# A change to a kernel

A Trainium2 kernel in Tile. Each change is traced through the code before it is run; then its result is given, and at the end why.

## The inputs

From the reference program:

~~~python
D_MODEL = 2048
BATCH = 1
SEQ = 256
DEPTH = 2
HEAD_DIM = 128
ATTN_WIDTH = D_MODEL // 2
N_Q_HEADS = ATTN_WIDTH // HEAD_DIM
N_KV_HEADS = N_Q_HEADS // 4
KV_WIDTH = N_KV_HEADS * HEAD_DIM
CONV_WIDTH = D_MODEL // 4
CONV_KERNEL = 31
SGU_WIDTH = D_MODEL // 4
SGU_HEAD_DIM = 128
SGU_HEADS = SGU_WIDTH // SGU_HEAD_DIM
CHUNK = 128
MIX_WIDTH = ATTN_WIDTH + CONV_WIDTH + SGU_WIDTH
IN_WIDTH = ATTN_WIDTH + 2 * KV_WIDTH + 2 * CONV_WIDTH + 2 * SGU_WIDTH
WINDOW = 128
BLOCK = 128
ROPE_THETA = 500000.0
ROT_DIM = HEAD_DIM // 4
D_FF = ((8 * D_MODEL // 3 + 255) // 256) * 256
EPS = 1e-6
kernel_name = "hybrid_parallel_groups_encoder"
_first_inputs = setup_inputs
_narrow_inputs = setup_inputs
~~~

The reference program's inputs, by name, type and shape:

~~~text
x: float32 [1, 256, 2048]
mix_norm_g: float32 [2, 2048]
w_in: float32 [2, 2048, 3584]
sink: float32 [2, 8]
conv_dw_w: float32 [2, 31, 512]
conv_dw_b: float32 [2, 512]
conv_ln_g: float32 [2, 512]
conv_ln_b: float32 [2, 512]
sgu_ln_g: float32 [2, 512]
sgu_ln_b: float32 [2, 512]
sgu_w: float32 [2, 4, 128, 128]
sgu_b: float32 [2, 4, 128]
w_out: float32 [2, 2048, 2048]
ffn_norm_g: float32 [2, 2048]
w_gate: float32 [2, 2048, 5632]
w_up: float32 [2, 2048, 5632]
w_down: float32 [2, 5632, 2048]
final_norm_g: float32 [2048]
~~~

## The kernel

This version passes the check below.

~~~python
import math
from contextlib import ExitStack
import numpy as np
import concourse.bass as bass
import concourse.tile as tile
from concourse import mybir
from concourse._compat import with_exitstack
F32 = mybir.dt.float32
F32R = mybir.dt.float32r
AF = mybir.ActivationFunctionType
ALU = mybir.AluOpType
AX = mybir.AxisListType
PSUM = bass.MemoryType.PSUM
P = 128
D = 2048
S = 256
DEPTH = 2
KT = D // P
NQ, NKV = 8, 2
FF = 5632
FT = FF // P
TAPS = 31
HALO = TAPS // 2
EPS = 1e-6
NEG = -3.0e38
SCALE = 1.0 / math.sqrt(128.0)
CH = 2048
HC = CH // 2
OFF_Q, OFF_K, OFF_V, OFF_CA, OFF_CG, OFF_U, OFF_VS = 0, 1024, 1280, 1536, 2048, 2560, 3072
MIX_FIRST = [0, 1, 2, 3, 4, 5, 6, 7, 12, 13, 14, 15]
MIX_CONV = [8, 9, 10, 11]
N_EARLY = 8
CONV_LATER = 1200
OUT_REST = [(late, m) for i in range(8) for late, m in ((0, 8 + i), (1, i))]
THIRDS = [(0, 16), (16, 16), (32, 12)]
C_G1, C_G2, C_GF = 0, 32, 64
C_L = 80
L_W, L_B, L_CG, L_CB, L_SINK, L_N = 0, 124, 128, 132, 136, 144
C_N = C_L + DEPTH * L_N
T_ID, T_MASK, T_COS, T_SIN, T_N = 0, 128, 640, 896, 1152
class Weights:
    AHEAD = 3
    def __init__(self, nc, w, raw_pool, split_pool):
        self.nc, self.w = nc, w
        self.n = w.shape[0]
        self.raw_pool, self.split_pool = raw_pool, split_pool
        self.raw, self.parts = {}, {}
        self.loaded = self.split_done = 0
        self.cur, self.off = -1, HC
    def load(self, pieces=1):
        i = self.loaded
        if i >= self.n:
            return
        t = self.raw_pool.tile([P, CH], F32, tag="raw", name=f"raw{i}")
        for k in range(pieces):
            c = slice(k * CH // pieces, (k + 1) * CH // pieces)
            self.nc.sync.dma_start(t[:, c], self.w[i, :, c])
        self.raw[i] = t
        self.loaded += 1
    def split(self, pieces=1):
        i = self.split_done
        if i >= 2 * self.n:
            return
        r = self.raw[i // 2][:, i % 2 * HC:(i % 2 + 1) * HC]
        h = self.split_pool.tile([P, HC], F32R, tag="wh", name=f"wh{i}")
        lo = self.split_pool.tile([P, HC], F32R, tag="wl", name=f"wl{i}")
        for k in range(pieces):
            c = slice(k * HC // pieces, (k + 1) * HC // pieces)
            self.nc.scalar.copy(out=h[:, c], in_=r[:, c])
            self.nc.vector.tensor_tensor(
                out=lo[:, c], in0=r[:, c], in1=h[:, c].bitcast(F32), op=ALU.subtract
            )
        self.parts[i] = (h, lo)
        self.split_done += 1
        if i % 2 == 1:
            self.raw.pop(i // 2)
            self.load()
    def take(self, n):
        if self.off == HC:
            self.parts.pop(self.cur, None)
            self.cur += 1
            self.off = 0
            while self.split_done <= min(self.cur + self.AHEAD, 2 * self.n - 1):
                self.split()
        h, lo = self.parts[self.cur]
        c = slice(self.off, self.off + n)
        self.off += n
        return h[:, c], lo[:, c]
@with_exitstack
def encoder_kernel(
    ctx: ExitStack,
    tc: tile.TileContext,
    xT: bass.AP,
    w: bass.AP,
    cst: bass.AP,
    lrow: bass.AP,
    tab: bass.AP,
    out: bass.AP,
):
    nc = tc.nc
    consts = ctx.enter_context(tc.tile_pool(name="consts", bufs=1))
    acts = ctx.enter_context(tc.tile_pool(name="acts", bufs=1))
    raw_pool = ctx.enter_context(tc.tile_pool(name="raw", bufs=3))
    split_pool = ctx.enter_context(tc.tile_pool(name="split", bufs=4))
    tmp = ctx.enter_context(tc.tile_pool(name="tmp", bufs=2))
    ps = ctx.enter_context(tc.tile_pool(name="ps", bufs=4, space=PSUM))
    pm = ctx.enter_context(tc.tile_pool(name="pm", bufs=3, space=PSUM))
    W = Weights(nc, w, raw_pool, split_pool)
    cs = consts.tile([P, C_N], F32, name="cs")
    tb = consts.tile([P, T_N], F32, name="tb")
    ones = consts.tile([P, P], F32, name="ones")
    eps = consts.tile([P, 1], F32, name="eps")
    mhalf = consts.tile([P, 2], F32, name="mhalf")
    zero = consts.tile([P, 1], F32, name="zero")
    nc.vector.memset(ones, 1.0)
    nc.vector.memset(eps, EPS)
    nc.vector.memset(mhalf, -0.5)
    nc.vector.memset(zero, 0.0)
    ident = tb[:, T_ID:T_ID + P]
    x = [acts.tile([P, S], F32, name=f"x{k}") for k in range(KT)]
    xs = [acts.tile([P, 2 * S], F32R, name=f"xs{k}") for k in range(KT)]
    hm = [acts.tile([P, 2, 2 * S], F32R, name=f"hm{k}") for k in range(KT // 2)]
    nc.sync.dma_start(cs, cst)
    nc.sync.dma_start(x[0], xT[:, 0, :])
    nc.sync.dma_start(x[1], xT[:, 1, :])
    W.load(pieces=4)
    for k in range(2, KT):
        nc.sync.dma_start(x[k], xT[:, k, :])
        if k in (5, 11):
            W.load()
    nc.sync.dma_start(tb, tab)
    def lcol(l, c, n=1):
        o = C_L + l * L_N + c
        return cs[:, o:o + n]
    def hm_part(i, part):
        return hm[i // 2][:, i % 2, part * S:(part + 1) * S]
    def hilo(dst_hi, dst_lo, src):
        nc.scalar.copy(out=dst_hi, in_=src)
        nc.vector.tensor_tensor(
            out=dst_lo, in0=src, in1=dst_hi.bitcast(F32), op=ALU.subtract
        )
    class Sums:
        def __init__(self, name):
            self.acc = tmp.tile([P, S], F32, tag="sqacc", name=f"sqacc_{name}")
            self.n = 0
        def add(self, k):
            if self.n == 0:
                nc.scalar.activation(self.acc, x[k], AF.Square)
            else:
                q = tmp.tile([P, S], F32, tag="sq", name="sq")
                nc.scalar.activation(q, x[k], AF.Square)
                nc.vector.tensor_tensor(out=self.acc, in0=self.acc, in1=q, op=ALU.add)
            self.n += 1
    def feed(k, gcol, sums):
        g = cs[:, gcol + k:gcol + k + 1]
        nc.scalar.activation(xs[k][:, :S], x[k], AF.Copy, scale=g)
        nc.vector.scalar_tensor_tensor(
            out=xs[k][:, S:], in0=x[k], scalar=g, in1=xs[k][:, :S].bitcast(F32),
            op0=ALU.mult, op1=ALU.subtract,
        )
        sums.add(k)
    def rstd_col(sq, n, name, own=""):
        pc = pm.tile([P, 512], F32, tag="pm" + own, name=f"pc_{name}", bufs=1 if own else 3)
        for t in range(2):
            nc.tensor.matmul(
                pc[:, t:t + 1], sq[:, t * P:(t + 1) * P], ones[:, 0:1], start=True, stop=True
            )
        c0 = tmp.tile([P, 2], F32, tag="c0" + own, name=f"c0_{name}")
        nc.vector.tensor_scalar(
            out=c0, in0=pc[:, 0:2], scalar1=1.0 / n, scalar2=EPS, op0=ALU.mult, op1=ALU.add
        )
        c1 = tmp.tile([P, 2], F32, tag="c1" + own, name=f"c1_{name}", bufs=3)
        nc.gpsimd.tensor_tensor(out=c1, in0=c0, in1=mhalf, op=ALU.pow)
        dg = tmp.tile([P, 2, P], F32, tag="dg" + own, name=f"dg_{name}", bufs=1)
        for t in range(2):
            nc.vector.tensor_scalar(
                out=dg[:, t, :], in0=ident, scalar1=c1[:, t:t + 1], scalar2=None, op0=ALU.mult
            )
        return c1, dg
    def rstd_bc(dg, name, own=""):
        pb = pm.tile([P, 512], F32, tag="pm" + own, name=f"pb_{name}", bufs=1 if own else 3)
        nc.tensor.matmul(
            pb[:, :S], ones, dg.rearrange("p a b -> p (a b)"), start=True, stop=True
        )
        r = tmp.tile([P, S], F32, tag="rbc" + own, name=f"rbc_{name}", bufs=1 if own else 2)
        nc.scalar.copy(out=r, in_=pb[:, :S])
        return r
    def norm(sums, name):
        col, dg = rstd_col(sums.acc, D, name)
        return col, rstd_bc(dg, name)
    def three(acc, wh, wl, xh, xl, first, last):
        nc.tensor.matmul(acc, wh, xh, start=first, stop=False)
        nc.tensor.matmul(acc, wh, xl, start=False, stop=False)
        nc.tensor.matmul(acc, wl, xh, start=False, stop=last)
    def xs_part(k, part):
        return xs[k][:, part * S:(part + 1) * S]
    def proj(kts, part, g):
        accs = [ps.tile([P, 512], F32, tag="ps", name=f"acc{i}") for i in range(g)]
        for i, k in enumerate(kts):
            wh, wl = W.take(g * P)
            for j in range(g):
                c = slice(j * P, (j + 1) * P)
                three(accs[j][:, :S], wh[:, c], wl[:, c], part(k, 0), part(k, 1),
                      i == 0, i == len(kts) - 1)
        return accs
    def proj_tok(width, g):
        accs = [ps.tile([P, 512], F32, tag="ps", name=f"acct{i}") for i in range(2)]
        for k in range(KT):
            wh, wl = W.take(width)
            for t in range(2):
                xh = xs[k][:, t * P:(t + 1) * P]
                xl = xs[k][:, S + t * P:S + (t + 1) * P]
                a = accs[t][:, :width]
                nc.tensor.matmul(a, xh, wh, start=(k == 0), stop=False)
                nc.tensor.matmul(a, xh, wl, start=False, stop=False)
                nc.tensor.matmul(a, xl, wh, start=False, stop=(k == KT - 1))
        return accs
    SWAP = [i + 16 if i < 16 else i - 16 for i in range(32)]
    def rope(t):
        sw = tmp.tile([32, 2, S], F32, tag="sw", name="sw", bufs=1)
        nc.vector.stream_shuffle(sw, t[:32], SWAP)
        cos = tb[:32, T_COS:T_COS + S].unsqueeze(1).to_broadcast([32, 2, S])
        sin = tb[:32, T_SIN:T_SIN + S].unsqueeze(1).to_broadcast([32, 2, S])
        nc.vector.tensor_tensor(out=sw, in0=sw, in1=sin, op=ALU.mult)
        nc.vector.tensor_tensor(out=t[:32], in0=t[:32], in1=cos, op=ALU.mult)
        nc.vector.tensor_tensor(out=t[:32], in0=t[:32], in1=sw, op=ALU.add)
    def scores(l, p, t, qT, kT, sc):
        g = p // 2
        pS = pm.tile([P, 2, S], F32, tag="pm", name="pS")
        for hh in range(2):
            nc.tensor.matmul(
                pS[:, hh, :], qT[:, hh, t * P:(t + 1) * P], kT[:, g, :], start=True, stop=True
            )
        sm = tmp.tile([P, 2, S + 1], F32, tag="sm", name="sm", bufs=4)
        mask = tb[:, T_MASK + t * S:T_MASK + (t + 1) * S].unsqueeze(1).to_broadcast([P, 2, S])
        nc.vector.scalar_tensor_tensor(
            out=sm[:, :, :S], in0=pS, scalar=sc[:, t:t + 1], in1=mask, op0=ALU.mult, op1=ALU.add
        )
        nc.vector.tensor_copy(sm[:, :, S], lcol(l, L_SINK + 2 * p, 2))
        nm = tmp.tile([P, 2], F32, tag="nm", name="nm", bufs=4)
        nc.vector.tensor_reduce(out=nm, in_=sm, axis=AX.X, op=ALU.max, negate=True)
        den = tmp.tile([P, 2], F32, tag="den", name="den", bufs=4)
        for hh in range(2):
            nc.scalar.activation(
                sm[:, hh, :], sm[:, hh, :], AF.Exp, bias=nm[:, hh:hh + 1],
                accum_out=den[:, hh:hh + 1],
            )
        rd = tmp.tile([P, 2], F32, tag="rd", name="rd", bufs=4)
        nc.vector.reciprocal(rd, den)
        for hh in range(2):
            nc.scalar.activation(
                sm[:, hh, :S], sm[:, hh, :S], AF.Copy, scale=rd[:, hh:hh + 1]
            )
        return sm
    def mix_values(p, t, sm, v):
        g = p // 2
        pT = pm.tile([P, 4, P], F32, tag="pm", name="pT")
        for hh in range(2):
            for kt in range(2):
                nc.tensor.transpose(
                    pT[:, 2 * hh + kt, :], sm[:, hh, kt * P:(kt + 1) * P], ident
                )
        pts = tmp.tile([P, 4, P], F32, tag="pts", name="pts")
        nc.scalar.copy(out=pts, in_=pT)
        po = pm.tile([P, 4, P], F32, tag="pm", name="po")
        for hh in range(2):
            for kt in range(2):
                nc.tensor.matmul(
                    po[:, hh, :], v[:, kt, g * P:(g + 1) * P], pts[:, 2 * hh + kt, :],
                    start=(kt == 0), stop=(kt == 1),
                )
        hilo(
            hm[p][:, :, t * P:(t + 1) * P], hm[p][:, :, S + t * P:S + (t + 1) * P], po[:, :2, :]
        )
    def glu(acc_a, acc_g, bc, cp):
        zg = tmp.tile([P, S], F32, tag="z", name="zg")
        nc.vector.tensor_tensor(out=zg, in0=acc_g[:, :S], in1=bc, op=ALU.mult)
        sg = tmp.tile([P, S], F32, tag="z2", name="sg")
        nc.scalar.activation(sg, zg, AF.Sigmoid)
        za = tmp.tile([P, S], F32, tag="z", name="za")
        nc.vector.tensor_tensor(out=za, in0=acc_a[:, :S], in1=bc, op=ALU.mult)
        nc.vector.tensor_tensor(out=cp[:, HALO:HALO + S], in0=za, in1=sg, op=ALU.mult)
    def conv_pair(l, pair, cpads, ys):
        for t in range(TAPS):
            for c in pair:
                cp, y, wt = cpads[c], ys[c], lcol(l, L_W + c * TAPS + t)
                if t == 0:
                    nc.vector.tensor_scalar(
                        out=y, in0=cp[:, 0:S], scalar1=wt, scalar2=lcol(l, L_B + c),
                        op0=ALU.mult, op1=ALU.add,
                    )
                else:
                    nc.vector.scalar_tensor_tensor(
                        out=y, in0=cp[:, t:t + S], scalar=wt, in1=y,
                        op0=ALU.mult, op1=ALU.add,
                    )
    def conv_norm(l, ys):
        s = tmp.tile([P, S], F32, tag="cs", name="csum", bufs=1)
        nc.vector.tensor_tensor(out=s, in0=ys[0], in1=ys[1], op=ALU.add)
        nc.vector.tensor_tensor(out=s, in0=s, in1=ys[2], op=ALU.add)
        nc.vector.tensor_tensor(out=s, in0=s, in1=ys[3], op=ALU.add)
        pmean = pm.tile([P, 512], F32, tag="pmc", name="pmean", bufs=1)
        nc.tensor.matmul(pmean[:, :S], ones, s, start=True, stop=True)
        mean = tmp.tile([P, S], F32, tag="cz", name="mean", bufs=1)
        nc.scalar.mul(mean, pmean[:, :S], 1.0 / 512)
        s2 = tmp.tile([P, S], F32, tag="cs", name="csq", bufs=1)
        for c in range(4):
            nc.vector.tensor_tensor(out=ys[c], in0=ys[c], in1=mean, op=ALU.subtract)
            if c == 0:
                nc.scalar.activation(s2, ys[c], AF.Square)
            else:
                q = tmp.tile([P, S], F32, tag="csq", name="cq", bufs=1)
                nc.scalar.activation(q, ys[c], AF.Square)
                nc.vector.tensor_tensor(out=s2, in0=s2, in1=q, op=ALU.add)
        _, dg = rstd_col(s2, 512, "cv", "c")
        r = rstd_bc(dg, "cv", "c")
        for c in range(4):
            nc.vector.tensor_tensor(out=ys[c], in0=ys[c], in1=r, op=ALU.mult)
            nc.scalar.activation(
                ys[c], ys[c], AF.Silu, bias=lcol(l, L_CB + c), scale=lcol(l, L_CG + c)
            )
            hilo(hm_part(8 + c, 0), hm_part(8 + c, 1), ys[c])
    def sgu_v(l, t, acc, rc, lr):
        vg = tmp.tile([P, 512], F32, tag="vg", name="vg")
        nc.scalar.activation(vg, acc, AF.Gelu, scale=rc[:, t:t + 1])
        st = tmp.tile([P, 6], F32, tag="bst", name="bst")
        nc.vector.bn_stats(out=st, in_=vg)
        mv = tmp.tile([P, 2], F32, tag="bmv", name="bmv")
        nc.vector.bn_aggr(out=mv, in_=st)
        ve = tmp.tile([P, 1], F32, tag="bve", name="bve")
        nc.vector.tensor_scalar(out=ve, in0=mv[:, 1:2], scalar1=EPS, scalar2=None, op0=ALU.add)
        rs = tmp.tile([P, 1], F32, tag="brs", name="brs")
        nc.gpsimd.tensor_tensor(out=rs, in0=ve, in1=mhalf[:, 0:1], op=ALU.pow)
        nc.vector.scalar_tensor_tensor(
            out=vg, in0=vg, scalar=mv[:, 0:1], in1=lr[:, 0:512], op0=ALU.subtract, op1=ALU.mult
        )
        nc.vector.scalar_tensor_tensor(
            out=vg, in0=vg, scalar=rs, in1=lr[:, 512:1024], op0=ALU.mult, op1=ALU.add
        )
        return vg
    def sgu_mix(vn, lr, spb):
        for h in range(4):
            psp = pm.tile([P, 4, P], F32, tag="pm", name="psp")
            for t in range(2):
                nc.tensor.matmul(
                    psp[:, t, :], vn[t][:, h * P:(h + 1) * P],
                    lr[:, 1536 + h * P:1536 + (h + 1) * P], start=True, stop=True,
                )
            bs = lr[:, 1024 + h * P:1024 + (h + 1) * P].unsqueeze(1).to_broadcast([P, 2, P])
            nc.vector.tensor_tensor(
                out=spb[h].rearrange("p (a b) -> p a b", a=2), in0=psp[:, :2, :], in1=bs,
                op=ALU.add,
            )
    def sgu_u(h, acc, bc, spb):
        z = tmp.tile([P, S], F32, tag="z", name="zu")
        nc.vector.tensor_tensor(out=z, in0=acc[:, :S], in1=bc, op=ALU.mult)
        ug = tmp.tile([P, S], F32, tag="z2", name="ug")
        nc.scalar.activation(ug, z, AF.Gelu)
        m = tmp.tile([P, S], F32, tag="z", name="mu")
        nc.vector.tensor_tensor(out=m, in0=ug, in1=spb[h], op=ALU.mult)
        hilo(hm_part(12 + h, 0), hm_part(12 + h, 1), m)
    W.split(pieces=2)
    sums = Sums("in")
    for k in range(KT):
        feed(k, C_G1, sums)
        if k % 4 == 1 and k < 10:
            W.split()
    for l in range(DEPTH):
        rc, bc = norm(sums, f"a{l}")
        lr = consts.tile([P, 2048], F32, tag="lr", name=f"lr{l}")
        nc.sync.dma_start(lr, lrow[l])
        cpads = [tmp.tile([P, S + 2 * HALO], F32, tag="cpad", name=f"cpad{c}", bufs=4)
                 for c in range(4)]
        ys = [tmp.tile([P, S], F32, tag="cy", name=f"cy{c}", bufs=4) for c in range(4)]
        for c in range(4):
            nc.gpsimd.memset(cpads[c][:, :HALO], 0.0)
            nc.gpsimd.memset(cpads[c][:, HALO + S:], 0.0)
        accs = proj(range(KT), xs_part, 4)
        for c in range(2):
            glu(accs[c], accs[2 + c], bc, cpads[c])
        with tc.high_priority(offset=-CONV_LATER):
            conv_pair(l, (0, 1), cpads, ys)
        sc = tmp.tile([P, 2], F32, tag="sc", name="sc")
        nc.vector.tensor_scalar(out=sc, in0=rc, scalar1=SCALE, scalar2=None, op0=ALU.mult)
        for c in range(2, 4):
            a = proj(range(KT), xs_part, 1)[0]
            g = proj(range(KT), xs_part, 1)[0]
            glu(a, g, bc, cpads[c])
        with tc.high_priority(offset=-CONV_LATER):
            conv_pair(l, (2, 3), cpads, ys)
            conv_norm(l, ys)
        kT = tmp.tile([P, 2, S], F32, tag="kT", name="kT", bufs=1)
        for g in range(2):
            a = proj(range(KT), xs_part, 1)[0]
            nc.vector.tensor_tensor(out=kT[:, g, :], in0=a[:, :S], in1=bc, op=ALU.mult)
        rope(kT)
        v = tmp.tile([P, 2, S], F32, tag="v", name="v", bufs=1)
        va = proj_tok(256, 1)
        for t in range(2):
            nc.scalar.activation(v[:, t, :], va[t][:, :S], AF.Copy, scale=rc[:, t:t + 1])
        before = []
        for p in range(4):
            qT = tmp.tile([P, 2, S], F32, tag="qT", name="qT", bufs=2)
            for hh in range(2):
                a = proj(range(KT), xs_part, 1)[0]
                nc.scalar.copy(out=qT[:, hh, :], in_=a[:, :S])
            rope(qT)
            now = [(p, t, scores(l, p, t, qT, kT, sc), v) for t in range(2)]
            for args in before:
                mix_values(*args)
            before = now
        for args in before:
            mix_values(*args)
        va = proj_tok(512, 1)
        vn = [sgu_v(l, t, va[t], rc, lr) for t in range(2)]
        spb = [tmp.tile([P, S], F32, tag="spb", name=f"spb{h}", bufs=4) for h in range(4)]
        sgu_mix(vn, lr, spb)
        for h in range(4):
            sgu_u(h, proj(range(KT), xs_part, 1)[0], bc, spb)
        sums = Sums(f"f{l}")
        def residual(m, a):
            nc.vector.tensor_tensor(out=x[m], in0=x[m], in1=a[:, :S], op=ALU.add)
        def finish(m, kts):
            residual(m, proj(kts, hm_part, 1)[0])
            feed(m, C_G2 + l * KT, sums)
        for m, a in enumerate(proj(MIX_FIRST, hm_part, 4)):
            residual(m, a)
        for m in range(4, N_EARLY):
            residual(m, proj(MIX_FIRST, hm_part, 1)[0])
        for kind, m in OUT_REST:
            finish(m, MIX_CONV if kind else MIX_FIRST + MIX_CONV)
        _, bc2 = norm(sums, f"b{l}")
        last_layer = l == DEPTH - 1
        sums = Sums(f"n{l}")
        for f0, fn in THIRDS:
            for j in range(fn):
                ag = proj(range(KT), xs_part, 1)[0]
                au = proj(range(KT), xs_part, 1)[0]
                z = tmp.tile([P, S], F32, tag="z", name="zf")
                nc.vector.tensor_tensor(out=z, in0=ag[:, :S], in1=bc2, op=ALU.mult)
                sg = tmp.tile([P, S], F32, tag="z2", name="sf")
                nc.scalar.activation(sg, z, AF.Silu)
                u = tmp.tile([P, S], F32, tag="z", name="uf")
                nc.vector.tensor_tensor(out=u, in0=au[:, :S], in1=bc2, op=ALU.mult)
                h = tmp.tile([P, S], F32, tag="z", name="hf")
                nc.vector.tensor_tensor(out=h, in0=u, in1=sg, op=ALU.mult)
                hilo(hm_part(j, 0), hm_part(j, 1), h)
            for m in range(KT):
                a = proj(range(fn), hm_part, 1)[0]
                nc.vector.tensor_tensor(out=x[m], in0=x[m], in1=a[:, :S], op=ALU.add)
                if f0 + fn == FT:
                    if last_layer:
                        sums.add(m)
                        nc.scalar.activation(
                            x[m], x[m], AF.Copy, scale=cs[:, C_GF + m:C_GF + m + 1]
                        )
                    else:
                        feed(m, C_G1 + (l + 1) * KT, sums)
    _, r = norm(sums, "fin")
    for k in range(KT):
        nc.vector.tensor_tensor(out=x[k], in0=x[k], in1=r, op=ALU.mult)
        nc.sync.dma_start(out[:, k, :], x[k])
def _pack_weights(w_in, w_out, w_gate, w_up, w_down):
    total = DEPTH * (w_in.shape[1] * w_in.shape[2] + D * D + 3 * D * FF)
    chunks = np.empty((total // (P * CH), P, CH), np.float32)
    pos = [0]
    def put(m, kts, col, g):
        n = len(kts) * g
        rows = m.reshape(-1, P, m.shape[1])
        seg = rows[list(kts), :, col:col + g].transpose(1, 0, 2).reshape(P, n)
        done = 0
        while done < n:
            c, o = divmod(pos[0], CH)
            k = min(n - done, CH - o)
            chunks[c, :, o:o + k] = seg[:, done:done + k]
            done += k
            pos[0] += k
    full = range(KT)
    for l in range(DEPTH):
        wi = w_in[l]
        first = np.concatenate(
            [wi[:, OFF_CA:OFF_CA + 256], wi[:, OFF_CG:OFF_CG + 256]], axis=1
        )
        put(first, full, 0, 512)
        for c in range(2, 4):
            put(wi, full, OFF_CA + c * P, P)
            put(wi, full, OFF_CG + c * P, P)
        for g in range(NKV):
            put(wi, full, OFF_K + g * P, P)
        put(wi, full, OFF_V, 256)
        for h in range(NQ):
            put(wi, full, OFF_Q + h * P, P)
        put(wi, full, OFF_VS, 512)
        for h in range(4):
            put(wi, full, OFF_U + h * P, P)
        put(w_out[l], MIX_FIRST, 0, 512)
        for m in range(4, N_EARLY):
            put(w_out[l], MIX_FIRST, m * P, P)
        for late, m in OUT_REST:
            put(w_out[l], MIX_CONV if late else MIX_FIRST + MIX_CONV, m * P, P)
        for f0, fn in THIRDS:
            for j in range(f0, f0 + fn):
                put(w_gate[l], full, j * P, P)
                put(w_up[l], full, j * P, P)
            for m in range(KT):
                put(w_down[l], range(f0, f0 + fn), m * P, P)
    assert pos[0] == chunks.shape[0] * CH
    return chunks
def _tables():
    tab = np.zeros((P, T_N), np.float32)
    tab[:, T_ID:T_ID + P] = np.eye(P, dtype=np.float32)
    q = np.arange(S)[:, None]
    k = np.arange(S)[None, :]
    mask = np.where(np.abs(q - k) <= 128, 0.0, NEG).astype(np.float32)
    tab[:, T_MASK:T_MASK + S] = mask[:P]
    tab[:, T_MASK + S:T_MASK + 2 * S] = mask[P:]
    pos = np.arange(S, dtype=np.float32)
    inv = np.float32(500000.0) ** (-np.arange(0, 32, 2, dtype=np.float32) / np.float32(32))
    ang = inv[:, None].astype(np.float32) * pos[None, :]
    tab[:16, T_COS:T_COS + S] = np.cos(ang)
    tab[16:32, T_COS:T_COS + S] = np.cos(ang)
    tab[:16, T_SIN:T_SIN + S] = -np.sin(ang)
    tab[16:32, T_SIN:T_SIN + S] = np.sin(ang)
    return tab
def _rows(a):
    return np.broadcast_to(a.reshape(1, -1), (P, a.size))
def kernel(**inputs):
    import concourse.bacc as _bacc
    from concourse.bass_utils import run_bass_kernel_spmd as _run
    a = {k: np.asarray(v) for k, v in inputs.items()}
    cst = np.empty((P, C_N), np.float32)
    lrow = np.empty((DEPTH, P, 2048), np.float32)
    cst[:, C_GF:C_GF + KT] = a["final_norm_g"].reshape(KT, P).T
    for l in range(DEPTH):
        cst[:, C_G1 + l * KT:C_G1 + (l + 1) * KT] = a["mix_norm_g"][l].reshape(KT, P).T
        cst[:, C_G2 + l * KT:C_G2 + (l + 1) * KT] = a["ffn_norm_g"][l].reshape(KT, P).T
        o = C_L + l * L_N
        cw = a["conv_dw_w"][l].reshape(TAPS, 4, P).transpose(2, 1, 0)
        cst[:, o + L_W:o + L_W + 4 * TAPS] = cw.reshape(P, 4 * TAPS)
        cst[:, o + L_B:o + L_B + 4] = a["conv_dw_b"][l].reshape(4, P).T
        cst[:, o + L_CG:o + L_CG + 4] = a["conv_ln_g"][l].reshape(4, P).T
        cst[:, o + L_CB:o + L_CB + 4] = a["conv_ln_b"][l].reshape(4, P).T
        cst[:, o + L_SINK:o + L_SINK + 8] = _rows(a["sink"][l])
        lrow[l, :, 0:512] = _rows(a["sgu_ln_g"][l])
        lrow[l, :, 512:1024] = _rows(a["sgu_ln_b"][l])
        lrow[l, :, 1024:1536] = _rows(a["sgu_b"][l])
        lrow[l, :, 1536:2048] = a["sgu_w"][l].transpose(2, 0, 1).reshape(P, 512)
    arrays = {
        "xT": np.ascontiguousarray(a["x"].reshape(S, KT, P).transpose(2, 1, 0)),
        "w": _pack_weights(a["w_in"], a["w_out"], a["w_gate"], a["w_up"], a["w_down"]),
        "cst": cst,
        "lrow": lrow,
        "tab": _tables(),
    }
    nc = _bacc.Bacc("TRN2", target_bir_lowering=False, num_devices=1)
    args = [
        nc.dram_tensor(k, v.shape, mybir.dt.from_np(v.dtype), kind="ExternalInput").ap()
        for k, v in arrays.items()
    ]
    args.append(nc.dram_tensor("out", (P, KT, S), F32, kind="ExternalOutput").ap())
    with tile.TileContext(nc, schedule_with_timeline_sim=True) as tc:
        encoder_kernel(tc, *args)
    r = _run(nc, [arrays], core_ids=[0])
    got = r.results[0]["out"]
    return np.ascontiguousarray(got.transpose(2, 1, 0).reshape(1, S, D))
~~~

## The check

Each version is built for the chip and then run in the instruction-level simulator with its race detector on. The run must end, and the outputs must be finite and agree with the reference within bounds. A version can fail by a data race, a semaphore race, a deadlock, NaN or inf, wrong values, a read of memory that it has not written, or a refusal by the build. The simulator fills memory that was never written with NaN and refuses most reads of bytes that still belong to an earlier tile. Tile gives a tile its slot at its first write; tiles of one tag take their slots in the order in which the code first writes them, while other ready work may be reordered; a deadlock over slots is found when the kernel is built.

## Change 1, to the kernel above

~~~diff
--- before.py
+++ after.py
@@ -117,18 +117,23 @@
     nc.vector.memset(mhalf, -0.5)
     nc.vector.memset(zero, 0.0)
     ident = tb[:, T_ID:T_ID + P]
+    warm = consts.tile([P, 1], F32, name="warm")
+    nc.scalar.activation(warm, zero, AF.Sigmoid)
     x = [acts.tile([P, S], F32, name=f"x{k}") for k in range(KT)]
     xs = [acts.tile([P, 2 * S], F32R, name=f"xs{k}") for k in range(KT)]
     hm = [acts.tile([P, 2, 2 * S], F32R, name=f"hm{k}") for k in range(KT // 2)]
-    nc.sync.dma_start(cs, cst)
+    nc.sync.dma_start(cs[:, :KT], cst[:, :KT])
     nc.sync.dma_start(x[0], xT[:, 0, :])
-    nc.sync.dma_start(x[1], xT[:, 1, :])
     W.load(pieces=4)
-    for k in range(2, KT):
+    for k in range(1, 4):
         nc.sync.dma_start(x[k], xT[:, k, :])
-        if k in (5, 11):
-            W.load()
-    nc.sync.dma_start(tb, tab)
+    W.load(pieces=2)
+    for k in range(4, 8):
+        nc.sync.dma_start(x[k], xT[:, k, :])
+    W.load(pieces=2)
+    nc.sync.dma_start(tb[:, :P], tab[:, :P])
+    for k in range(8, KT):
+        nc.sync.dma_start(x[k], xT[:, k, :])
     def lcol(l, c, n=1):
         o = C_L + l * L_N + c
         return cs[:, o:o + n]
@@ -194,6 +199,28 @@
         nc.tensor.matmul(acc, wl, xh, start=False, stop=last)
     def xs_part(k, part):
         return xs[k][:, part * S:(part + 1) * S]
+    def wide(kts, both):
+        acc = ps.tile([P, 2 * S], F32, tag="ps", name="accw")
+        for i, k in enumerate(kts):
+            wh, wl = W.take(P)
+            xhl = both(k)
+            nc.tensor.matmul(acc, wh, xhl, start=(i == 0), stop=False)
+            nc.tensor.matmul(acc[:, :S], wl, xhl[:, :S], start=False, stop=(i == len(kts) - 1))
+        return acc
+    def scaled(acc, bc):
+        low = tmp.tile([P, S], F32, tag="z2", name="low")
+        nc.scalar.copy(out=low, in_=acc[:, S:])
+        z = tmp.tile([P, S], F32, tag="z", bufs=3, name="zw")
+        nc.vector.tensor_tensor(out=z, in0=acc[:, :S], in1=low, op=ALU.add)
+        nc.vector.tensor_tensor(out=z, in0=z, in1=bc, op=ALU.mult)
+        return z
+    def hm_both(i):
+        return hm[i // 2][:, i % 2, :]
+    def residual(m, acc, halves):
+        for i in range(halves):
+            nc.vector.tensor_tensor(
+                out=x[m], in0=x[m], in1=acc[:, i * S:(i + 1) * S], op=ALU.add
+            )
     def proj(kts, part, g):
         accs = [ps.tile([P, 512], F32, tag="ps", name=f"acc{i}") for i in range(g)]
         for i, k in enumerate(kts):
@@ -273,11 +300,11 @@
             hm[p][:, :, t * P:(t + 1) * P], hm[p][:, :, S + t * P:S + (t + 1) * P], po[:, :2, :]
         )
     def glu(acc_a, acc_g, bc, cp):
-        zg = tmp.tile([P, S], F32, tag="z", name="zg")
+        zg = tmp.tile([P, S], F32, tag="z", bufs=3, name="zg")
         nc.vector.tensor_tensor(out=zg, in0=acc_g[:, :S], in1=bc, op=ALU.mult)
         sg = tmp.tile([P, S], F32, tag="z2", name="sg")
         nc.scalar.activation(sg, zg, AF.Sigmoid)
-        za = tmp.tile([P, S], F32, tag="z", name="za")
+        za = tmp.tile([P, S], F32, tag="z", bufs=3, name="za")
         nc.vector.tensor_tensor(out=za, in0=acc_a[:, :S], in1=bc, op=ALU.mult)
         nc.vector.tensor_tensor(out=cp[:, HALO:HALO + S], in0=za, in1=sg, op=ALU.mult)
     def conv_pair(l, pair, cpads, ys):
@@ -352,29 +379,28 @@
                 op=ALU.add,
             )
     def sgu_u(h, acc, bc, spb):
-        z = tmp.tile([P, S], F32, tag="z", name="zu")
+        z = tmp.tile([P, S], F32, tag="z", bufs=3, name="zu")
         nc.vector.tensor_tensor(out=z, in0=acc[:, :S], in1=bc, op=ALU.mult)
         ug = tmp.tile([P, S], F32, tag="z2", name="ug")
         nc.scalar.activation(ug, z, AF.Gelu)
-        m = tmp.tile([P, S], F32, tag="z", name="mu")
+        m = tmp.tile([P, S], F32, tag="z", bufs=3, name="mu")
         nc.vector.tensor_tensor(out=m, in0=ug, in1=spb[h], op=ALU.mult)
         hilo(hm_part(12 + h, 0), hm_part(12 + h, 1), m)
-    W.split(pieces=2)
     sums = Sums("in")
     for k in range(KT):
         feed(k, C_G1, sums)
-        if k % 4 == 1 and k < 10:
-            W.split()
+        if k % 2 == 0 and k < 8:
+            W.split(pieces=2 if k < 4 else 1)
     for l in range(DEPTH):
         rc, bc = norm(sums, f"a{l}")
-        lr = consts.tile([P, 2048], F32, tag="lr", name=f"lr{l}")
-        nc.sync.dma_start(lr, lrow[l])
         cpads = [tmp.tile([P, S + 2 * HALO], F32, tag="cpad", name=f"cpad{c}", bufs=4)
                  for c in range(4)]
         ys = [tmp.tile([P, S], F32, tag="cy", name=f"cy{c}", bufs=4) for c in range(4)]
         for c in range(4):
             nc.gpsimd.memset(cpads[c][:, :HALO], 0.0)
             nc.gpsimd.memset(cpads[c][:, HALO + S:], 0.0)
+        if l == 0:
+            nc.sync.dma_start(cs[:, KT:], cst[:, KT:])
         accs = proj(range(KT), xs_part, 4)
         for c in range(2):
             glu(accs[c], accs[2 + c], bc, cpads[c])
@@ -389,6 +415,10 @@
         with tc.high_priority(offset=-CONV_LATER):
             conv_pair(l, (2, 3), cpads, ys)
             conv_norm(l, ys)
+        if l == 0:
+            nc.sync.dma_start(tb[:, P:], tab[:, P:])
+        lr = consts.tile([P, 2048], F32, tag="lr", name=f"lr{l}")
+        nc.sync.dma_start(lr, lrow[l])
         kT = tmp.tile([P, 2, S], F32, tag="kT", name="kT", bufs=1)
         for g in range(2):
             a = proj(range(KT), xs_part, 1)[0]
@@ -418,15 +448,13 @@
         for h in range(4):
             sgu_u(h, proj(range(KT), xs_part, 1)[0], bc, spb)
         sums = Sums(f"f{l}")
-        def residual(m, a):
-            nc.vector.tensor_tensor(out=x[m], in0=x[m], in1=a[:, :S], op=ALU.add)
         def finish(m, kts):
-            residual(m, proj(kts, hm_part, 1)[0])
+            residual(m, wide(kts, hm_both), 2)
             feed(m, C_G2 + l * KT, sums)
         for m, a in enumerate(proj(MIX_FIRST, hm_part, 4)):
-            residual(m, a)
+            residual(m, a, 1)
         for m in range(4, N_EARLY):
-            residual(m, proj(MIX_FIRST, hm_part, 1)[0])
+            residual(m, wide(MIX_FIRST, hm_both), 2)
         for kind, m in OUT_REST:
             finish(m, MIX_CONV if kind else MIX_FIRST + MIX_CONV)
         _, bc2 = norm(sums, f"b{l}")
@@ -434,20 +462,16 @@
         sums = Sums(f"n{l}")
         for f0, fn in THIRDS:
             for j in range(fn):
-                ag = proj(range(KT), xs_part, 1)[0]
-                au = proj(range(KT), xs_part, 1)[0]
-                z = tmp.tile([P, S], F32, tag="z", name="zf")
-                nc.vector.tensor_tensor(out=z, in0=ag[:, :S], in1=bc2, op=ALU.mult)
-                sg = tmp.tile([P, S], F32, tag="z2", name="sf")
-                nc.scalar.activation(sg, z, AF.Silu)
-                u = tmp.tile([P, S], F32, tag="z", name="uf")
-                nc.vector.tensor_tensor(out=u, in0=au[:, :S], in1=bc2, op=ALU.mult)
-                h = tmp.tile([P, S], F32, tag="z", name="hf")
-                nc.vector.tensor_tensor(out=h, in0=u, in1=sg, op=ALU.mult)
+                ag = wide(range(KT), lambda k: xs[k])
+                au = wide(range(KT), lambda k: xs[k])
+                z = scaled(ag, bc2)
+                u = scaled(au, bc2)
+                nc.scalar.activation(z, z, AF.Silu)
+                h = tmp.tile([P, S], F32, tag="z2", name="hf")
+                nc.vector.tensor_tensor(out=h, in0=u, in1=z, op=ALU.mult)
                 hilo(hm_part(j, 0), hm_part(j, 1), h)
             for m in range(KT):
-                a = proj(range(fn), hm_part, 1)[0]
-                nc.vector.tensor_tensor(out=x[m], in0=x[m], in1=a[:, :S], op=ALU.add)
+                residual(m, wide(range(fn), hm_both), 2)
                 if f0 + fn == FT:
                     if last_layer:
                         sums.add(m)
@@ -456,9 +480,11 @@
                         )
                     else:
                         feed(m, C_G1 + (l + 1) * KT, sums)
-    _, r = norm(sums, "fin")
+    _, dg = rstd_col(sums.acc, D, "fin")
+    pb = pm.tile([P, 512], F32, tag="pm", name="pb_fin")
+    nc.tensor.matmul(pb[:, :S], ones, dg.rearrange("p a b -> p (a b)"), start=True, stop=True)
     for k in range(KT):
-        nc.vector.tensor_tensor(out=x[k], in0=x[k], in1=r, op=ALU.mult)
+        nc.vector.tensor_tensor(out=x[k], in0=x[k], in1=pb[:, :S], op=ALU.mult)
         nc.sync.dma_start(out[:, k, :], x[k])
 def _pack_weights(w_in, w_out, w_gate, w_up, w_down):
     total = DEPTH * (w_in.shape[1] * w_in.shape[2] + D * D + 3 * D * FF)
~~~

### Trace

1. Hunks in order.
- `warm` is a new [P,1] consts tile, written by a Sigmoid of `zero`.
- The `cs` load is cut to columns 0..15 first. The x and weight loads are reordered, and `tb` is loaded in columns 0..127 only.
- New helpers are `wide` (tag "ps", [P,512] F32), `scaled` (tags "z2" and "z"), `hm_both`, and an outer `residual` with `halves`.
- Tag "z" goes from 2 to 3 buffers in `glu`, `sgu_u` and `scaled`.
- The first splits move to k = 0, 2, 4, 6.
- `lr` allocation and DMA move below the conv code. `cs[:, KT:]` loads before the first `proj`, and `tb[:, P:]` before `kT`.
- The out projection (all but the first group of four), gate/up and down move to `wide`.
- The final norm reads `pb` in PSUM directly.

2. Warm-up. `nc.vector.memset(zero, 0.0)` precedes the read in the code, and nobody reads `warm`. Sigmoid here only costs a table load. It is legal.

3. Does anything read `cs` columns 16 and up before their DMA? The initial `feed(k, C_G1, sums)` reads column 0+k, k = 0..15, inside `cs[:, :KT]`. `norm` uses `ones`, `ident` and `mhalf`, with EPS as an immediate. The first `lcol` is in `conv_pair`, written after `cs[:, KT:]` is loaded. C_G2 = 32, C_GF = 64 and layer 1's C_G1 + 16 come later still. Every column has a writer first.

4. `tb`: `rstd_col` for "a0" reads `ident`, columns 0..127, loaded before the feeds. `conv_norm` reads `ident` too. Cos/sin at 640 and 896 are first read in `rope(kT)`, and the mask at 128 in `scores`. Both stand after `nc.sync.dma_start(tb[:, P:], tab[:, P:])`. If dependency tracking held that DMA behind the delayed `conv_norm` reads of `ident`, could a cycle form? `conv_norm` needs `ys`, constants loaded earlier, its own tags ("cs", "cz", "pmc", "c0c" and the like) and `hm`. None waits on rope, so such an edge would be slow but acyclic.

5. `lr`: tag "lr" has one slot. For l = 0 the DMA is its first write, and `sgu_v`/`sgu_mix` read it later. For l = 1 the DMA waits for layer 0's sgu readers. They precede every layer-1 load in the code, and the weight loads they need sit earlier on the sync queue. No wait points forward.

6. Weight stream. Three loads fill raw slots 0..2. Split 0 (k=0) and split 1 (k=2) read raw0; split 1 then issues load 3 into raw0's slot. Splits 2 and 3 (k=4, 6) read raw1, and load 4 follows. After that `split_done` = 4, as before. First `take`: cur = 0, `4 <= 3` is false. At cur = 1, split 4 needs the slot of parts 0, whose matmuls are all written already. In `wide`, both matmuls on `wh` and `wl` are written before the next `take`, so a middle trip behaves alike. At the end, `min(..., 2n-1)` bounds it.
Does the packing order still match? `wide` takes P per k, exactly as `proj(..., 1)` did, with gate before up and `fn` takes per down column. The offsets stay the same.

7. `wide` arithmetic and PSUM. The tile is 512 × 4 = 2048 bytes, one bank. At i = 0, `nc.tensor.matmul(acc, wh, xhl, start=True...)` clears the bank's bits and writes all 512 columns with wh·xh | wh·xl. Then `acc[:, :S]` with wl·xh, start False, finds bits set and adds. At i = 1, start False adds over all 512. At i = 15, the last matmul carries stop. The start is never repeated, so no partial sum is lost. The sum of halves is wh·xh + wl·xh + wh·xl, the same three terms as `three`. Moving width 512 is the permitted maximum.
Columns S.. never receive a matmul with stop=True. The PSUM page of the Trainium skill says the last flag has no observable effect on hardware and a synchronised read of a partial sum is allowed. The stopping matmul is last in the same bank, after the final write of the upper half. How the check regards the upper half without a stop of its own is not printed; the written bits there are set.

8. Operands of `wide`. `xs[k]` is [P,512] F32R with hi in 0..255 and lo in 256..511. `hm[i // 2][:, i % 2, :]` is [P,512] laid out as `hm_part` uses it. For the third group fn = 12, indices 0..11 are all written by that group's `hilo`. MIX_FIRST's 12..15 come from `sgu_u`, and 8..11 from `conv_norm`, which is written earlier in the code despite its lower priority.

9. `scaled`. ScalarE copies `acc[:, S:]`, then VectorE adds `acc[:, :S]` and the SBUF `low`. Only one PSUM input is used, and the true dependency through `low` keeps the two engines off the bank at once. The multiply by `bc` is in place at equal addresses. `z` is then Silu'd in place, and `u` is independent: h = u·silu(gate) is correct.
Slots: "z2" (2) is taken by low_g, low_u, h. h takes low_g's slot, already read by the add for z. Next trip low_g takes low_u's slot, low_u takes h's after `hilo`. "z" (3) is taken by z0, u0, z1, then u1 waits for z0, whose last reader is the h product. No circular wait. Every allocation with tag "z" carries bufs=3: zg, za, zu, mu, zw.

10. `residual`. With halves=2 the two VectorE adds read `acc[:, 0:256]` and `acc[:, 256:512]`, one PSUM input each. With halves=1 it serves `proj(MIX_FIRST, hm_part, 4)`, whose accumulators hold everything in the first half. Swapping these would have read unwritten columns, but the calls match. Rows 0..7 still get MIX_CONV later through `finish`.

11. Final norm. `pb` is written in [:S], then 16 VectorE products read it with x[k] from SBUF; one PSUM input. Tag "pm" keeps pool bufs 3. Banks: ps 4 + pm 3 + pmc 1 = 8, as before.

12. SBUF space, bytes per partition, padded to 32.
- consts: 1472 + 4608 + 512 + 96 + 32 + 8192 = 14912.
- acts: 16384 + 32768 + 32768 = 81920. raw: 24576. split: 32768.
- tmp: sqacc 2048, sq 2048, c0/c1/dg 1184, the same with "c" 1184, rbc 2048, rbcc 1024, sw 2048, sm 8320, nm/den/rd 384, pts 4096, z 3072, z2 2048, cpad 4608, cy 4096, cs/cz/csq 3072, vg 4096, the four bn tags 256, spb 4096, sc 64, kT 2048, v 2048, qT 4096; together 57984.
- Total: 14912 + 81920 + 24576 + 32768 + 57984 = 212160. The limit is about 208 KiB, about 212,800, so about 650 bytes remain. It fits if the usable figure is about that.

13. Weighing. No certain fault appeared. The riskiest new access is the read of `acc[:, S:]`; it is closed by `nc.tensor.matmul(acc, wh, xhl, start=(i == 0), stop=False)`, which writes all 512 columns on every trip. The remaining doubts are the thin SBUF margin and the missing stop on the upper half. A pass is the forecast.

Verdict before the run: it passes the check (chance of passing: 88 in 100).

### Result

The version passed the check.

## Why change 1 passed

A near version read memory that it had not written, or went out of bounds:

~~~text
RuntimeError: Attempt to read data for sbuf tensor cs_76 (id: 6) accessed memory that's uninitialized
~~~

From that version to this one:

~~~diff
--- before.py
+++ after.py
@@ -400,4 +400,6 @@
             nc.gpsimd.memset(cpads[c][:, :HALO], 0.0)
             nc.gpsimd.memset(cpads[c][:, HALO + S:], 0.0)
+        if l == 0:
+            nc.sync.dma_start(cs[:, KT:], cst[:, KT:])
         accs = proj(range(KT), xs_part, 4)
         for c in range(2):
@@ -407,6 +409,4 @@
         sc = tmp.tile([P, 2], F32, tag="sc", name="sc")
         nc.vector.tensor_scalar(out=sc, in0=rc, scalar1=SCALE, scalar2=None, op0=ALU.mult)
-        if l == 0:
-            nc.sync.dma_start(cs[:, KT:], cst[:, KT:])
         for c in range(2, 4):
             a = proj(range(KT), xs_part, 1)[0]
~~~

In the code, `conv_pair(l, (0, 1), cpads, ys)` is the first user of `lcol`: it reads taps and bias from `cs` at column 80 and up. The start-up load now covers only `cs[:, :KT]`, columns 0 to 15. Those columns suffice for the initial `feed(k, C_G1, sums)`, but not for the convolution. What keeps the version right is `nc.sync.dma_start(cs[:, KT:], cst[:, KT:])`, traced before `accs = proj(range(KT), xs_part, 4)` and so before `conv_pair`. Tile can then record a read after write.

The near version traced that DMA after `conv_pair(l, (0, 1), cpads, ys)` and the `sc` computation. The convolution's read had no earlier writer to wait for; lowering its priority adds no dependency. Its run reported an uninitialized read of `cs_76`. The message names the tensor, not the instruction; the first-pair convolution is the likely reader. The rule, from the code and this message, is that a tile's bytes need a writer traced before their first reader.

The split table load keeps the same order: `tb[:, :P]` precedes `rstd_col`, and `tb[:, P:]` precedes `rope(kT)`. In `wide`, the start matmul writes all 512 columns before either half is read.

On a chip. No chip run of this version is shown, and a pass in the simulator leaves that open.

The trace in hindsight. The forecast was right. Step 3 decided it: it found the first `lcol` in `conv_pair`, written after the load of `cs[:, KT:]`, which is exactly the order that the near version broke. Recounted, the SBUF total is 212160 bytes against about 212,800, leaving about 650, and PSUM uses 4 + 3 + 1 = 8 banks; the split count before the first layer is 4, as before. The run settles two open doubts for the checker: the build accepted the thin SBUF margin of step 12, and the upper half of `acc`, which never gets a stop flag (step 7), was accepted when read. Step 7 rested partly on behaviour of the check that is not printed, and said so.

To carry over. When one constant load is split and part of it is moved later, list the first traced reader of each column range, low-priority blocks included, and check that the DMA for that range is traced before it.
